# A change to a kernel

A Trainium2 kernel in raw Bass for eight cores. Each change is traced through the code before it is run; then its result is given, and at the end why.

## The reference

~~~python
import jax, jax.numpy as jnp
from jax import lax
import numpy as np
D_MODEL = 1024
BATCH = 4
SEQ = 4096
DEPTH = 1
CHUNK = 64
HEAD_DIM = 64
FOX_HEADS = 8
FOX_WIDTH = FOX_HEADS * HEAD_DIM
SGU_GROUPS = 8
SGU_GROUP_DIM = 64
SGU_WIDTH = SGU_GROUPS * SGU_GROUP_DIM
SGU_LEN = 128
Q_BLOCK = 128
N_BRANCH = 2
D_FF = 4 * D_MODEL
IN_COLS = 3 * FOX_WIDTH + FOX_HEADS + 2 * SGU_WIDTH + N_BRANCH * D_MODEL
EPS = 1e-6
kernel_name = "hybrid_fox_gmlp_gated_block"
def rmsnorm(x, g):
    xf = x.astype(jnp.float32)
    y = xf * lax.rsqrt(jnp.mean(xf * xf, axis=-1, keepdims=True) + EPS)
    return (y * g.astype(jnp.float32)).astype(x.dtype)
def layernorm(x, g, b):
    xf = x.astype(jnp.float32)
    mu = jnp.mean(xf, axis=-1, keepdims=True)
    xc = xf - mu
    y = xc * lax.rsqrt(jnp.mean(xc * xc, axis=-1, keepdims=True) + EPS)
    return (y * g.astype(jnp.float32) + b.astype(jnp.float32)).astype(x.dtype)
def forgetting_attention(q, k, v, logf):
    b, s, h, dh = q.shape
    c = jnp.cumsum(logf, axis=1)
    c_bh = jnp.transpose(c, (0, 2, 1))
    scale = dh ** -0.5
    outs = []
    for i in range(s // Q_BLOCK):
        s0 = i * Q_BLOCK
        e = s0 + Q_BLOCK
        logits = jnp.einsum('bqhd,bkhd->bhqk', q[:, s0:e], k[:, :e]).astype(jnp.float32) * scale
        logits = logits + c_bh[:, :, s0:e, None] - c_bh[:, :, None, :e]
        qpos = s0 + jnp.arange(Q_BLOCK)
        mask = qpos[:, None] >= jnp.arange(e)[None, :]
        logits = jnp.where(mask[None, None], logits, -jnp.inf)
        p = jax.nn.softmax(logits, axis=-1)
        outs.append(jnp.einsum('bhqk,bkhd->bqhd', p.astype(v.dtype), v[:, :e]))
    return jnp.concatenate(outs, axis=1)
def spatial_gating(u, v, ln_g, ln_b, w_s, b_s):
    b, s, _ = v.shape
    v = layernorm(v, ln_g, ln_b)
    vc = v.reshape(b, s // SGU_LEN, SGU_LEN, SGU_GROUPS, SGU_GROUP_DIM)
    chunk_id = jnp.arange(SGU_LEN) // CHUNK
    mask = chunk_id[None, :] <= chunk_id[:, None]
    w = jnp.where(mask[None], w_s, 0)
    mixed = jnp.einsum('gij,bnjgc->bnigc', w, vc) + jnp.transpose(b_s)[None, None, :, :, None]
    return u * mixed.reshape(b, s, SGU_WIDTH)
def setup_inputs(seed: int = 0) -> dict:
    key = jax.random.key(seed)
    ks = jax.random.split(key, 16)
    f32 = jnp.float32
    nrm = lambda k, shape, fan_in: jax.random.normal(k, shape, f32) * (fan_in ** -0.5)
    return {
        "x": jax.random.normal(ks[0], (BATCH, SEQ, D_MODEL), f32),
        "norm1_g": 1.0 + 0.02 * jax.random.normal(ks[1], (DEPTH, D_MODEL), f32),
        "w_in": nrm(ks[2], (DEPTH, D_MODEL, IN_COLS), D_MODEL),
        "b_f": jax.random.uniform(ks[3], (DEPTH, FOX_HEADS), f32, 1.0, 3.0),
        "ln_v_g": 1.0 + 0.02 * jax.random.normal(ks[4], (DEPTH, SGU_WIDTH), f32),
        "ln_v_b": 0.02 * jax.random.normal(ks[5], (DEPTH, SGU_WIDTH), f32),
        "w_sgu": nrm(ks[6], (DEPTH, SGU_GROUPS, SGU_LEN, SGU_LEN), SGU_LEN),
        "b_sgu": 1.0 + 0.1 * jax.random.normal(ks[7], (DEPTH, SGU_GROUPS, SGU_LEN), f32),
        "w_a": nrm(ks[8], (DEPTH, FOX_WIDTH, D_MODEL), FOX_WIDTH),
        "w_b": nrm(ks[9], (DEPTH, SGU_WIDTH, D_MODEL), SGU_WIDTH),
        "w_o": nrm(ks[10], (DEPTH, D_MODEL, D_MODEL), D_MODEL),
        "norm2_g": 1.0 + 0.02 * jax.random.normal(ks[11], (DEPTH, D_MODEL), f32),
        "w_up": nrm(ks[12], (DEPTH, D_MODEL, D_FF), D_MODEL),
        "w_down": nrm(ks[13], (DEPTH, D_FF, D_MODEL), D_FF),
        "normf_g": 1.0 + 0.02 * jax.random.normal(ks[14], (D_MODEL,), f32),
    }
def reference(x, norm1_g, w_in, b_f, ln_v_g, ln_v_b, w_sgu, b_sgu, w_a, w_b, w_o,
              norm2_g, w_up, w_down, normf_g):
    bsz, seq, _ = x.shape
    splits = np.cumsum([FOX_WIDTH, FOX_WIDTH, FOX_WIDTH, FOX_HEADS, SGU_WIDTH, SGU_WIDTH])
    for l in range(DEPTH):
        h = rmsnorm(x, norm1_g[l])
        p = h @ w_in[l]
        q, k, v, f_logit, u, sv, gates = jnp.split(p, splits, axis=-1)
        heads = (bsz, seq, FOX_HEADS, HEAD_DIM)
        logf = jax.nn.log_sigmoid((f_logit + b_f[l]).astype(jnp.float32))
        y_a = forgetting_attention(q.reshape(heads), k.reshape(heads), v.reshape(heads), logf)
        y_a = y_a.reshape(bsz, seq, FOX_WIDTH) @ w_a[l]
        y_b = spatial_gating(jax.nn.gelu(u), jax.nn.gelu(sv), ln_v_g[l], ln_v_b[l],
                             w_sgu[l], b_sgu[l]) @ w_b[l]
        g_a, g_b = jnp.split(gates, N_BRANCH, axis=-1)
        merged = jax.nn.sigmoid(g_a) * y_a + jax.nn.sigmoid(g_b) * y_b
        x = x + merged @ w_o[l]
        h2 = rmsnorm(x, norm2_g[l])
        x = x + jnp.square(jax.nn.relu(h2 @ w_up[l])) @ w_down[l]
    return rmsnorm(x, normf_g)
~~~

## The kernel

This version passes the check below. Parts that the changes do not touch are left out, as marked.

~~~python
import contextlib
from collections import deque
import numpy as np
import concourse.bass as bass
import concourse.mybir as mybir
from concourse.bass_utils import run_bass_kernel_spmd
F32 = mybir.dt.float32
BF16 = mybir.dt.bfloat16
AF = mybir.ActivationFunctionType
ALU = mybir.AluOpType
D = 1024
T = 2048
NH = 8
EPS = 1e-6
NEG = -240000.0
NAUG = 6
NIND = 16
KROWS = 64 + NAUG + NIND
class Buf:
    __slots__ = ("name", "w", "r", "rd", "cnt", "alias")
    def __init__(self, name):
        self.name = name
        self.w = None
        self.r = {}
        self.rd = []
        self.cnt = 0
        self.alias = []
class Op:
    __slots__ = ("eng", "fn", "deps", "sem", "val", "signal", "dma")
    def __init__(self, eng, fn, dma=False):
        self.eng = eng
        self.fn = fn
        self.deps = []
        self.sem = None
        self.val = None
        self.signal = False
        self.dma = dma
class Sched:
    ENGS = ("pe", "act", "dve", "pool", "sp")
    def __init__(self, nc):
        self.nc = nc
        self.ops = {e: [] for e in self.ENGS}
# ... lines 43 to 74 left out
    def op(self, eng, fn, reads=(), writes=()):
        return self._add(Op(eng, fn), reads, writes)
    def dma(self, eng, fn, reads=(), writes=(), sbuf=None):
        o = Op(eng, fn, dma=True)
        o.sem = sbuf
        sbuf.cnt += 1
        o.val = 16 * sbuf.cnt
        return self._add(o, reads, writes)
    def emit(self, stack):
        nc = self.nc
        eng_sem = {e: stack.enter_context(nc.semaphore("s_" + e)) for e in self.ENGS}
        bufsems = {}
        for e in self.ENGS:
            c = 0
            for o in self.ops[e]:
                if o.dma:
                    b = o.sem
                    if id(b) not in bufsems:
                        bufsems[id(b)] = stack.enter_context(nc.semaphore("d_" + b.name))
# ... lines 94 to 123 left out
KB = 1024
OFF_P = 0
OFF_T = 9 * KB
OFF_W = 19 * KB
OFF_HO = 43 * KB
OFF_VP = 75 * KB
OFF_QT = 107 * KB + 512
OFF_KP = 123 * KB + 512
OFF_QP = 139 * KB + 512
OFF_PT = 147 * KB + 512
OFF_X0 = 153 * KB + 512
OFF_X1 = 169 * KB + 512
OFF_SQ = 185 * KB + 512
OFF_HP = 193 * KB + 512
OFF_KS = 201 * KB + 512
OFF_AS = 205 * KB + 512
OFF_MG = OFF_KP
OFF_H2 = 155 * KB + 512
OFF_XR = 187 * KB + 512
ARENA = 207 * KB + 512
C_Q, C_K, C_V, C_F, C_U, C_SV, C_GA, C_GB = 0, 512, 1024, 1536, 1544, 2056, 2568, 3592
CST = 128 * 4
def build():
    nc = bass.Bass("TRN2", target_bir_lowering=False)
    dt_in = lambda n, s: nc.dram_tensor(n, s, F32, kind="ExternalInput").ap()
# ... lines 149 to 166 left out
    out_d = nc.dram_tensor("out", [4, 128, 8 * 512], F32, kind="ExternalOutput").ap()
    scrt_d = nc.dram_tensor("scrt", [4, 128, 4096], BF16, kind="Internal").ap()
    scrk_d = nc.dram_tensor("scrk", [NH * NAUG, 4096], BF16, kind="Internal").ap()
    scrq_d = nc.dram_tensor("scrq", [NH * NAUG, T], BF16, kind="Internal").ap()
    st = contextlib.ExitStack()
    with st:
        S = Sched(nc)
        arena = nc.alloc_sbuf_tensor("arena", [128, ARENA // 4], F32)
# ... lines 175 to 177 left out
        def reg(name, segs, parts=(0, 128)):
            assert name not in Bn, name
            b = Buf(name)
            for n2, (segs2, parts2) in ext.items():
                if parts[0] < parts2[1] and parts2[0] < parts[1]:
                    if any(o1 < o2 + l2 and o2 < o1 + l1 for o1, l1 in segs for o2, l2 in segs2):
                        b.alias.append(Bn[n2])
                        Bn[n2].alias.append(b)
            Bn[name] = b
            ext[name] = (segs, parts)
            return b
        def B(name):
            return Bn[name]
        def at(name, cols, dt, off, bufs=True, parts=(0, 128)):
            nb = cols * (4 if dt == F32 else 2)
            assert off + nb <= ARENA, name
            t = nc.alloc_sbuf_tensor_at(name, [128, cols], dt, offset=base + off)
            if bufs:
                reg(name, [(off, nb)], parts)
            return t
        pcur = [OFF_P]
        def palloc(name, cols, dt):
            nb = (cols * (4 if dt == F32 else 2) + 31) // 32 * 32
            t = at(name, cols, dt, pcur[0])
            pcur[0] += nb
            assert pcur[0] <= OFF_T
            return t
# ... lines 205 to 239 left out
        AK = at("AK", 8 * 48, BF16, sm + 1568)
        AQ = at("AQ", 4 * 48, BF16, sm + 2336)
        WV, WK, WQ = [at(n, 4096, BF16, OFF_W + 8 * KB * i) for i, n in enumerate(("WV", "WK", "WQ"))]
        hown = at("hown", 8 * T, BF16, OFF_HO, False)
        hprev = at("hprev", 8 * 512, BF16, OFF_HP, False)
        for kc in range(8):
# ... lines 246 to 248 left out
        VP = at("VP", 32 * 516, BF16, OFF_VP, False)
# ... lines 250 to 252 left out
        QT = at("QT", 4 * T, BF16, OFF_QT, False)
# ... lines 254 to 265 left out
        PT = [at("PT%d" % i, 1024, BF16, OFF_PT + 2 * KB * i) for i in range(3)]
# ... lines 267 to 271 left out
        for kc in range(8):
# ... lines 273 to 277 left out
        WU, WSV = [at(n, 4096, BF16, OFF_W + 8 * KB * i) for i, n in enumerate(("WU", "WSV"))]
# ... lines 279 to 284 left out
        for I in range(4):
# ... lines 286 to 293 left out
        for dc in range(8):
# ... lines 295 to 299 left out
        for dc in range(8):
# ... lines 301 to 303 left out
        for kc in range(8):
# ... lines 305 to 307 left out
        for kc in range(8):
# ... lines 309 to 319 left out
        pss = nc.alloc_psum_tensor("pss", [128, 8 * 512], F32)
        def ps(b, n=1):
            return pss[:, b * 512:(b + n) * 512]
        PB = []
# ... lines 324 to 328 left out
        def mm(out, lhsT, rhs, start, stop, r, w):
            S.op("pe", lambda e, a=(out, lhsT, rhs, start, stop): e.matmul(a[0], a[1], a[2], start=a[3], stop=a[4]), r, w)
        def act(out, in_, func, r, w, scale=1.0, bias=None):
            if bias is None:
                S.op("act", lambda e, a=(out, in_, func, scale): e.activation(out=a[0], in_=a[1], func=a[2], scale=a[3]), r, w)
            else:
                S.op("act", lambda e, a=(out, in_, func, scale, bias): e.activation(out=a[0], in_=a[1], func=a[2], scale=a[3], bias=a[4]), r, w)
        def acopy(out, in_, r, w):
            S.op("act", lambda e, a=(out, in_): e.copy(a[0], a[1]), r, w)
        def tt(eng, out, in0, in1, op, r, w):
            S.op(eng, lambda e, a=(out, in0, in1, op): e.tensor_tensor(a[0], a[1], a[2], a[3]), r, w)
        def ts(eng, out, in0, s1, s2, op0, op1, r, w):
            S.op(eng, lambda e, a=(out, in0, s1, s2, op0, op1): e.tensor_scalar(a[0], a[1], a[2], a[3], a[4], a[5]), r, w)
        def stt(out, in0, sc, in1, op0, op1, r, w):
            S.op("dve", lambda e, a=(out, in0, sc, in1, op0, op1): e.scalar_tensor_tensor(
                out=a[0], in0=a[1], scalar=a[2], in1=a[3], op0=a[4], op1=a[5]), r, w)
        def cp(eng, out, in_, r, w):
            S.op(eng, lambda e, a=(out, in_): e.tensor_copy(a[0], a[1]), r, w)
        def memset(eng, ap, v, w, r=()):
            S.op(eng, lambda e, a=(ap, v): e.memset(a[0], a[1]), r, w)
        def ld(eng, out, in_, wbuf, r=()):
            S.dma(eng, lambda e, a=(out, in_): e.dma_start(out=a[0], in_=a[1]), r, [wbuf], wbuf)
        order = []
        for I in range(4):
            order += [(1, I), (0, I)]
        def xload(pos, eng="pool"):
            own, I = order[pos]
            src = xown_d if own else xprev_d
            i_ = pos % 2
            for hf in range(4):
                bf = B("xb%d%d" % (i_, hf))
                S.dma(eng, lambda e, a=(xbuf[i_][:, hf * 1024:(hf + 1) * 1024], src[I, :, hf * 1024:(hf + 1) * 1024]): e.dma_start(out=a[0], in_=a[1]),
                      [], [bf], bf if eng == "pool" else Buf("xs%d" % hf))
        memset("dve", epsT[:], EPS, [B("epsT")])
        ld("act", gains[:], gains_d[:, :], B("gains"))
# ... lines 364 to 367 left out
        for i in range(4):
            ld("pool", WV[:, i * 1024:(i + 1) * 1024], wproj_d[0][:, i * 1024:(i + 1) * 1024], B("WV%d" % i), [B("xb03")] if i == 0 else [])
        xload(1)
        ld("pool", WK[:], wproj_d[1], B("WK"))
# ... lines 372 to 390 left out
        def hsl(pos, kc, c0, n):
            own, I = order[pos]
            if own:
                return hown[:, kc * T + I * 512 + c0:kc * T + I * 512 + c0 + n]
            return hprev[:, kc * 512 + c0:kc * 512 + c0 + n]
        def hbuf(pos, kc):
            own, I = order[pos]
            return B("ho%d_%d" % (kc, I)) if own else B("hp%d" % kc)
        ring = [6, 7, 0, 1, 2, 3, 4, 5]
        rk = [0]
        def fbank():
            b = ring[rk[0] % len(ring)]
            rk[0] += 1
            return b
        PASS = 0.2155
        late = deque()
        def later(n, fn):
            late.append([n, fn])
        def flush_late():
            while late:
                late.popleft()[1]()
        def sq_q(pos):
            i_ = pos % 2
            def mk(kc):
                return (0.0, lambda: act(sq[:, kc * 512:(kc + 1) * 512], xbuf[i_][:, kc * 512:(kc + 1) * 512], AF.Square,
                                         [B("xb%d%d" % (i_, kc // 2))], [B("sq%d" % kc)]))
            return [mk(kc) for kc in range(8)]
        rdone, fdone = set(), set()
        def rms_q(pos):
            i_ = pos % 2
            c = {}
            def q(j):
                if j == 0:
                    c["b"] = fbank()
                pb = c["b"]
                for kc in range(4 * j, 4 * j + 4):
                    mm(ps(pb), onesb[:], sq[:, kc * 512:(kc + 1) * 512], kc == 0, kc == 7, [B("sq%d" % kc), B("onesb")], [PB[pb]])
                if j == 1:
                    def fin():
                        act(rstd[i_][:], ps(pb), AF.Ln, [PB[pb], B("epsT")], [B("rstd%d" % i_)], scale=1.0 / 1024.0, bias=epsT[:, 0:1])
                        act(rstd[i_][:], rstd[i_][:], AF.Exp, [B("rstd%d" % i_)], [B("rstd%d" % i_)], scale=-0.5)
                        rdone.add(pos)
                    later(1, fin)
            return [(4 * PASS, lambda: q(0)), (4 * PASS, lambda: q(1))]
        def stt_q(pos):
            i_ = pos % 2
            def mk(kc):
                return (0.0, lambda: stt_1(pos, kc))
            return [mk(kc) for kc in range(8)]
        def stt_1(pos, kc):
            i_ = pos % 2
            while pos not in rdone:
                late.popleft()[1]()
            stt(hsl(pos, kc, 0, 512), xbuf[i_][:, kc * 512:(kc + 1) * 512], g1(kc), rstd[i_][:], ALU.mult, ALU.mult,
                                         [B("xb%d%d" % (i_, kc // 2)), B("rstd%d" % i_), B("gains")], [hbuf(pos, kc)])
        def unit_q(mms, evict):
            c = {}
            def q(j):
                if j == 0:
                    c["b"] = fbank()
                for kc in range(4 * j, 4 * j + 4):
                    mms(c["b"], kc)
                if j == 1:
                    evict(c["b"])
            return [(4 * PASS, lambda: q(0)), (4 * PASS, lambda: q(1))]
        def v_q(pos, blk):
            own, I = order[pos]
            gb = (4 * own + I) * 4 + blk
            def mms(pv, kc):
                mm(ps(pv), hsl(pos, kc, blk * 128, 128), WV[:, kc * 512:(kc + 1) * 512], kc == 0, kc == 7, [hbuf(pos, kc), B("WV%d" % (kc // 2))], [PB[pv]])
            def evict(pv):
                pv4 = ps(pv).rearrange("p (q e d) -> p q e d", e=2, d=64)
                cp("dve", VP4[:, gb, :, 0:64], pv4[:, :, 0, :], [PB[pv]], [B("VP%d" % gb)])
                cp("dve", VP4[:, gb, :, 65:129], pv4[:, :, 1, :], [PB[pv]], [B("VP%d" % gb)])
            return unit_q(mms, evict)
        def f_q(pos):
            own, I = order[pos]
            ci = 4 * own + I
            def q():
                pb = fbank()
                for blk in range(4):
                    for kc in range(8):
                        mm(pss[:, pb * 512 + blk * 8:pb * 512 + blk * 8 + 8], hsl(pos, kc, blk * 128, 128), wf[:, kc * 8:(kc + 1) * 8],
                           kc == 0, kc == 7, [hbuf(pos, kc), B("wf")], [PB[pb]])
                tt("dve", zt[:], pss[:, pb * 512:pb * 512 + 32], bfb[:], ALU.add, [PB[pb], B("bfb")], [B("zt")])
                def fin():
                    act(et[:], zt[:], AF.Exp, [B("zt")], [B("et")], scale=-1.0)
                    act(spt_all[:, ci * 32:(ci + 1) * 32], et[:], AF.Ln, [B("et")], [B("spt%d" % ci)], bias=1.0)
                    fdone.add(pos)
                later(2, fin)
            return [(0.85, q)]
        ksn = [0]
        def kq_q(pos, p, isq):
            own, I = order[pos]
            ci = 4 * own + I
            wt, wn = (WQ, "WQ") if isq else (WK, "WK")
            def mms(pb, kc):
                mm(ps(pb), wt[:, kc * 512 + p * 128:kc * 512 + (p + 1) * 128], hsl(pos, kc, 0, 512), kc == 0, kc == 7, [hbuf(pos, kc), B(wn)], [PB[pb]])
            def evict(pb):
                if isq:
                    cp("dve", QT[:, p * T + I * 512:p * T + (I + 1) * 512], ps(pb), [PB[pb]], [B("QT%d_%d" % (p, I))])
                else:
                    ki = ksn[0] % 4
                    ksn[0] += 1
                    cp("dve", kst[ki][:], ps(pb), [PB[pb]], [B("kst%d" % ki)])
                    S.dma("sp", lambda e, a=(scrt_d[p, :, ci * 512:(ci + 1) * 512], kst[ki][:]): e.dma_start(out=a[0], in_=a[1]),
                          [B("kst%d" % ki)], [B("scrt%d_%d" % (p, ci))], B("kst%d" % ki))
            return unit_q(mms, evict)
        SPA = [B("spt%d" % i) for i in range(8)]
        sp3 = spt_all[:, :].rearrange("p (b h) -> p b h", h=8)
# ... lines 501 to 503 left out
        def fin_tot(c):
            def q():
                while 2 * c not in fdone or 2 * c + 1 not in fdone:
                    late.popleft()[1]()
                pb = fbank()
                for h in range(8):
                    mm(pss[0:32, pb * 512 + h:pb * 512 + h + 1], sp3[:, :, h], onesf[:, 0:1], True, True, SPA + [B("onesf")], [PB[pb]])
                cp("dve", totT[0:32, :], pss[0:32, pb * 512:pb * 512 + 8], [PB[pb]], [B("totT")])
                t_b = totT[0:32, :].unsqueeze(1).broadcast_to([32, 4, 8])
                for o in range(2):
                    b0 = 16 * o + 4 * c
                    tt("dve", xfin[0:32, o * 32:(o + 1) * 32].rearrange("p (b h) -> p b h", h=8),
                       bexp[0:32, b0:b0 + 4].unsqueeze(2).broadcast_to([32, 4, 8]), t_b, ALU.mult, [B("bexp"), B("totT")], [B("xfin")])
            return [(0.5, q)]
        def fin_cum(c):
            def q():
                pb = fbank()
                o = pss[:, pb * 512:pb * 512 + 64]
                mm(o, trif[:], spo[:, :, c * 32:(c + 1) * 32], True, False, [B("trif"), B("spt%d" % c), B("spt%d" % (4 + c))], [PB[pb]])
                mm(o, onesf[0:32, :], xfin[0:32, :], False, True, [B("onesf"), B("xfin")], [PB[pb]])
                cp("dve", hia[:], o, [PB[pb]], [B("hia")])
                tt("dve", r1a[:], o, hia[:], ALU.subtract, [PB[pb], B("hia")], [B("r1a")])
                cp("dve", loa[:], r1a[:], [B("r1a")], [B("loa")])
                tt("dve", r2a[:], r1a[:], loa[:], ALU.subtract, [B("r1a"), B("loa")], [B("r2a")])
                cp("dve", lo2a[:], r2a[:], [B("r2a")], [B("lo2a")])
                for j, (tb, tn) in enumerate(((hia, "hia"), (loa, "loa"), (lo2a, "lo2a"))):
                    v = tb[:, :].rearrange("p (b h) -> p b h", h=8)
                    cp("dve", AK4[:, :, :, 3 + j], v, [B(tn)], [B("AK")])
                    ts("dve", AQ4[:, :, :, j], v[:, 4:8, :], -8.0, None, ALU.mult, ALU.bypass, [B(tn)], [B("AQ")])
            return [(0.5, q)]
        ac = [0]
        def fin_tr(c, kind):
            def q():
                pb = fbank()
                sg = ac[0] % 2
                ac[0] += 1
                src, sn, b0 = (AQ, "AQ", 0) if kind == 2 else (AK, "AK", 4 * kind)
                for b4 in range(4):
                    mm(pss[0:48, pb * 512 + b4 * 128:pb * 512 + (b4 + 1) * 128], src[:, (b0 + b4) * 48:(b0 + b4 + 1) * 48], identb[:], True, True,
                       [B(sn), B("identb")], [PB[pb]])
                cp("dve", astg[sg][0:48, :], pss[0:48, pb * 512:(pb + 1) * 512], [PB[pb]], [B("astg%d" % sg)])
                if kind == 2:
                    dst, dB = scrq_d[:, c * 512:(c + 1) * 512], B("scrq%d" % c)
                else:
                    ci = 4 * kind + c
                    dst, dB = scrk_d[:, ci * 512:(ci + 1) * 512], B("scrk%d" % ci)
                S.dma("sp", lambda e, a=(dst, astg[sg][0:48, :]): e.dma_start(out=a[0], in_=a[1]), [B("astg%d" % sg)], [dB], B("astg%d" % sg))
            return [(0.3, q)]
        def headload(n):
            I, h = divmod(n, NH)
            kb, p, r0 = n % 2, h // 2, 64 * (h % 2)
            w = 512 * (I + 1)
            o2 = lambda ap: ap.rearrange("p (o t) -> p o t", o=2)[:, :, 0:w]
            cs = [o * 4 + i for o in range(2) for i in range(I + 1)]
            qs = slice(I * 512, (I + 1) * 512)
            ld("sp", o2(KpT[kb][0:64, :]), o2(scrt_d[p, r0:r0 + 64, :]), B("Kd%d" % kb), [B("scrt%d_%d" % (p, ci)) for ci in cs])
            ld("sp", QpT[kb][0:64, qs], QT[r0:r0 + 64, p * T + I * 512:p * T + (I + 1) * 512], B("Qd%d" % kb), [B("QT%d_%d" % (p, I))])
            ld("sp", o2(KpT[kb][64:64 + NAUG, :]), o2(scrk_d[h * NAUG:(h + 1) * NAUG, :]), B("Ka%d" % kb), [B("scrk%d" % ci) for ci in cs])
            ld("sp", QpT[kb][64:64 + NAUG, qs], scrq_d[h * NAUG:(h + 1) * NAUG, qs], B("Qa%d" % kb), [B("scrq%d" % I)])
        def lg_q(dc, I, j):
            li = (dc * 4 + I) * 2 + j
            wg = Wg[dc % 2]
            def mms(pb, kc):
                mm(ps(pb), wg[:, j * 1024 + kc * 128:j * 1024 + (kc + 1) * 128], hown[:, kc * T + I * 512:kc * T + (I + 1) * 512], kc == 0, kc == 7,
                   [B("Wg%d" % (dc % 2)), B("ho%d_%d" % (kc, I))], [PB[pb]])
            def evict(pb):
                cp("dve", lg[li][:], ps(pb), [PB[pb]], [B("lg%d" % li)])
            return unit_q(mms, evict)
        def gload(dc):
            ld("pool", Wg[dc % 2][:], wmrg_d[dc][:, 1024:3072], B("Wg%d" % (dc % 2)))
        def sv_q(b):
            I, q_ = divmod(b, 4)
            def mms(pb, kc):
                mm(ps(pb), hown[:, kc * T + b * 128:kc * T + (b + 1) * 128], WSV[:, kc * 512:(kc + 1) * 512], kc == 0, kc == 7,
                   [B("ho%d_%d" % (kc, I)), B("WSV")], [PB[pb]])
            def evict(pb):
                gt, gB = g32[b % 4], B("g32%d" % (b % 4))
                s6, s6B, b4 = st6[b % 2], B("st6%d" % (b % 2)), b % 4
                act(gt[:], ps(pb), AF.Gelu, [PB[pb]], [gB])
                S.op("dve", lambda e, a=(s6[:, 0:6], gt[:]): e.bn_stats(a[0], a[1]), [gB], [s6B])
                S.op("dve", lambda e, a=(mv[b4][:, 0:2], s6[:, 0:6]): e.bn_aggr(a[0], a[1]), [s6B], [B("mv%d" % b4)])
                ts("dve", tv[b4][:], mv[b4][:, 1:2], EPS, None, ALU.add, ALU.bypass, [B("mv%d" % b4)], [B("tv%d" % b4)])
                tt("pool", rsv[b4][:], tv[b4][:], mhalf[:], ALU.pow, [B("tv%d" % b4), B("mhalf")], [B("rsv%d" % b4)])
                def nrm():
                    ts("dve", gt[:], gt[:], mv[b4][:, 0:1], rsv[b4][:, 0:1], ALU.subtract, ALU.mult, [gB, B("mv%d" % b4), B("rsv%d" % b4)], [gB])
                    tt("pool", vln[b4][:], gt[:], lng[:], ALU.mult, [gB, B("lng")], [B("vln%d" % b4)])
                    vdone.add(b)
                later(4, nrm)
            return unit_q(mms, evict)
        vdone = set()
        def u_q(n):
            I, cc = divmod(n, 4)
            def mms(pb, kc):
                mm(ps(pb), WU[:, kc * 512 + cc * 128:kc * 512 + (cc + 1) * 128], hown[:, kc * T + I * 512:kc * T + (I + 1) * 512],
                   kc == 0, kc == 7, [B("WU"), B("ho%d_%d" % (kc, I))], [PB[pb]])
            def evict(pb):
                act(uT[:, cc * T + I * 512:cc * T + (I + 1) * 512], ps(pb), AF.Gelu, [PB[pb]], [B("uT%d_%d" % (I, q_)) for q_ in range(4)])
            return unit_q(mms, evict)
        def mix_q(b):
            def q():
                while b not in vdone:
                    late.popleft()[1]()
                pb = fbank()
                vl, vB = vln[b % 4], B("vln%d" % (b % 4))
                i2 = 0
                for g in range(8):
                    pr, gp = g // 2, g % 2
                    mm(pss[gp * 64:(gp + 1) * 64, pb * 512 + pr * 128:pb * 512 + (pr + 1) * 128], vl[:, g * 64:(g + 1) * 64],
                       wsTb[:, g * 128:(g + 1) * 128], True, True, [vB, B("wsTb")], [PB[pb]])
                tt("dve", stmp[i2][:], ps(pb), bsT[:], ALU.add, [PB[pb], B("bsT")], [B("stmp%d" % i2)])
                uv = uT[:, :].rearrange("p (c t) -> p c t", t=T)[:, :, b * 128:(b + 1) * 128]
                uB = B("uT%d_%d" % (b // 4, b % 4))
                tt("dve", uv, stmp[i2][:, :].rearrange("p (c t) -> p c t", t=128), uv, ALU.mult, [B("stmp%d" % i2), uB], [uB])
            return [(0.6, q)]
        def bias2():
            pb = fbank()
            for g in range(8):
                pr, gp = g // 2, g % 2
                mm(pss[gp * 64:(gp + 1) * 64, pb * 512 + pr * 128:pb * 512 + (pr + 1) * 128], onesb[:, 0:64], wsTb[:, g * 128:(g + 1) * 128], True, True,
                   [B("onesb"), B("wsTb")], [PB[pb]])
            for pr in range(4):
                stt(bsT[:, pr * 128:(pr + 1) * 128], pss[:, pb * 512 + pr * 128:pb * 512 + (pr + 1) * 128], lnbT[:, pr:pr + 1], bsT[:, pr * 128:(pr + 1) * 128],
                    ALU.mult, ALU.add, [PB[pb], B("lnbT"), B("bsT")], [B("bsT")])
        def bundle(dc):
            if dc < NLG:
                ld("pool", Ws[dc][:], wmrg_d[dc][:, 0:1024], B("Ws%d" % dc))
            else:
                ld("pool", Wb[dc % 2][:], wmrg_d[dc], B("Wb%d" % (dc % 2)))
        NLG = 3
        def weave(qs, pieces, per):
            out, pieces = [], list(pieces)
            for q in qs:
                out.append(q)
                out += pieces[:per]
                pieces = pieces[per:]
            return out + pieces
        def step_fill(it):
            if it[0] > 0.0 and late:
                for l_ in late:
                    l_[0] -= 1
                rest = []
                while late:
                    l_ = late.popleft()
                    if l_[0] <= 0:
                        l_[1]()
                    else:
                        rest.append(l_)
                late.extend(rest)
            it[1]()
            return it[0]
        def run(qs):
            for it in qs:
                step_fill(it)
        def ev(fn):
            return [(0.0, fn)]
        def small_loads():
            ld("pool", wsTb[:], wsT_d[:, :], B("wsTb"))
            ld("sp", lng[:], lnv_d[0:1, :].broadcast_to([128, 512]), B("lng"))
            ld("sp", lnbT[:], lnbT_d[:, :], B("lnbT"))
            ld("sp", bsT[:], bsgu_d[:, :], B("bsT"))
        def warm(n):
            pb = fbank()
            for _ in range(n):
                mm(ps(pb), PT[0][:, 0:128], PT[0][:, 0:512], True, True, [B("PT0")], [PB[pb]])
        warm(16)
        run(sq_q(0) + rms_q(0))
        flush_late()
        run(stt_q(0))
        xload(2)
        warm(12)
        vb = [fbank() for _ in range(4)]
        for kc in range(8):
# ... lines 676 to 678 left out
        for blk in range(4):
            pv4 = ps(vb[blk]).rearrange("p (q e d) -> p q e d", e=2, d=64)
            for e in range(2):
                cp("dve", VP4[:, 16 + blk, :, 65 * e:65 * e + 64], pv4[:, :, e, :], [PB[vb[blk]]], [B("VP%d" % (16 + blk))])
        run(f_q(0))
        warm(32)
        run(sq_q(1) + rms_q(1))
        flush_late()
        run(stt_q(1))
        xload(3)
        warm(8)
        run(v_q(1, 0) + v_q(1, 1) + f_q(1) + v_q(1, 2) + fin_tot(0) + v_q(1, 3))
        run(kq_q(0, 0, False) + fin_cum(0) + kq_q(1, 0, False) + kq_q(0, 1, False) + fin_tr(0, 0) + kq_q(0, 2, False) + fin_tr(0, 1) + fin_tr(0, 2))
        run(kq_q(0, 0, True))
        headload(0)
        headload(1)
        run(kq_q(0, 3, False) + kq_q(1, 1, False))
        ring[:] = [5, 6, 7, 4]
        run(weave(kq_q(1, 2, False) + kq_q(1, 3, False), sq_q(2), 2))
        run(kq_q(0, 1, True) + rms_q(2))
        run(weave(kq_q(0, 2, True) + kq_q(0, 3, True), stt_q(2), 2))
        flush_late()
        ring[:] = [5, 6, 7]
        def chunk_list(c):
            o, e = 2 * c, 2 * c + 1
            qs = []
            if c == 1:
                qs += weave(kq_q(o, 0, False) + kq_q(o, 0, True), sq_q(e), 2)
                qs += ev(lambda: xload(o + 2))
                qs += f_q(o) + rms_q(e)
                qs += weave(v_q(o, 0) + v_q(o, 1) + v_q(o, 2) + kq_q(o, 1, False), stt_q(e), 1)
# ... lines 710 to 714 left out
            if c < 3:
                qs += ev(lambda: xload(e + 2))
            qs += vs.pop(0)
            qs += f_q(e)
            qs += kq_q(e, 0, False)
            vs += [v_q(e, blk) for blk in range(4)]
            qs += vs.pop(0)
            qs += fin_tot(c)
            qs += vs.pop(0)
            qs += fin_cum(c)
            qs += vs.pop(0)
            qs += kq_q(o, 1, False) if c > 1 else []
            for kind in range(3):
                qs += fin_tr(c, kind)
                if vs:
                    qs += vs.pop(0)
            while vs:
                qs += vs.pop(0)
            qs += [("ready", c)]
            t1 = kq_q(e, 1, False) + kq_q(o, 1, True) + [("pair", (c, 1))]
            if c < 3:
# ... lines 736 to 742 left out
                if c < 2:
                    qs += ev(lambda: xload(o + 4))
                qs += kq_q(e, 3, False)
                qs += rms_q(e + 2)
            else:
                qs += t1 + kq_q(o, 2, False) + kq_q(e, 2, False) + kq_q(o, 2, True) + [("pair", (c, 2))]
                qs += kq_q(o, 3, False) + kq_q(e, 3, False) + kq_q(o, 3, True)
                qs += [("pair", (c, 3))]
            return qs
        def lg_list():
            qs = []
            for dc in range(NLG):
                for I in range(4):
                    for j in range(2):
                        qs += lg_q(dc, I, j)
                if dc + 2 < NLG:
                    qs += ev(lambda dc=dc: gload(dc + 2))
                if dc == 0:
                    qs += ev(lambda: memset("pool", wsTb[64:128, :].rearrange("p (g i) -> p g i", i=128)[:, :, 0:64], 0.0, [B("wsTb")], [B("wsTb")]))
                    qs += ev(lambda: (ld("pool", WU[:], wproj_d[3], B("WU")), ld("pool", WSV[:], wproj_d[4], B("WSV"))))
            return qs
        fill = deque()
        for c in range(1, 4):
            fill.extend(chunk_list(c))
            if c == 1:
                fill.extend(ev(small_loads))
            fill.append(("win", c))
        fill.extend(lg_list())
        fill.append(("win", 4))
        done = set()
        def pop_fill():
            it = fill.popleft()
            if isinstance(it[0], str):
                done.add(it)
                return 0.0
            return step_fill(it)
        def ensure(marker):
            while marker not in done:
                pop_fill()
        def slab(blk, h):
            b0 = blk * 516 + (h // 2) * 129 + 64 * (h % 2)
            return VP[:, b0:b0 + 65]
        steps = []
        for n in range(4 * NH):
            I = n // NH
# ... lines 788 to 793 left out
            for gi, g in enumerate(gl):
                steps.append((n, g, gi, gi == len(gl) - 1, 2 if gi < len(gl) - 1 else 1))
        G = len(steps)
        def emit_S(k):
            n, g, gi, last, nb = steps[k]
            I = n // NH
            if gi == 0:
                if n % NH == 0 and I > 0:
                    ensure(("ready", I))
            kb = n % 2
            for j, q0, bi, co, dg in g:
                pb = 2 * (k % 2) + bi
                w = 512 - q0
                mm(pss[:, pb * 512 + co:pb * 512 + co + w], KpT[kb][0:KROWS, j * 128:(j + 1) * 128],
                   QpT[kb][0:KROWS, I * 512 + q0:(I + 1) * 512], True, not dg,
                   [B(n_ + "%d" % kb) for n_ in ("Kd", "Ka", "Ki", "Qd", "Qa", "Qi")], [PB[pb]])
                if dg:
                    mm(pss[:, pb * 512 + co:pb * 512 + co + 128], identb[:], trimaskb[:], False, True,
                       [B("identb"), B("trimaskb")], [PB[pb]])
        def emit_E(k):
            n, g, gi, last, nb = steps[k]
            sb = 2 * (k % 2)
            act(PT[k % 3][:, 0:512 * nb], ps(sb, nb), AF.Exp, [PB[sb + i] for i in range(nb)], [B("PT%d" % (k % 3))], scale=0.125)
        pend = []
        def emit_PV(k):
# ... lines 819 to 827 left out
            if last:
                e = h % 2
                ri, yi = n % 2, (n // 2) % 2
                y3 = pss[:, yb * 512:yb * 512 + 260].rearrange("p (q c) -> p q c", c=65)
                dc_, d0 = (0, 1) if e else (64, 0)
                S.op("dve", lambda e_, a=(rec[ri][:, :], y3[:, :, dc_]): e_.reciprocal(a[0], a[1]), [PB[yb]], [B("rec%d" % ri)])
                tt("dve", yst[yi][:, :].rearrange("p (q c) -> p q c", c=128)[:, :, 64 * e:64 * e + 64], y3[:, :, d0:d0 + 64],
                   rec[ri][:, :].unsqueeze(2).broadcast_to([128, 4, 64]), ALU.mult, [PB[yb], B("rec%d" % ri)], [B("yst%d" % yi)])
                if e:
                    def tr():
                        p = h // 2
                        tb = fbank()
                        for qb in range(4):
                            mm(pss[:, tb * 512 + qb * 128:tb * 512 + (qb + 1) * 128], yst[yi][:, qb * 128:(qb + 1) * 128], identb[:], True, True,
                               [B("yst%d" % yi), B("identb")], [PB[tb]])
                        cp("dve", yaT[:, p * T + I * 512:p * T + (I + 1) * 512], ps(tb), [PB[tb]], [B("ya%d_%d" % (p, I))])
                    pend.append((k + 2, tr))
        wsum = [0.0] * 4
        for s_ in steps:
            wsum[s_[0] // NH] += 0.94 if s_[4] == 2 else 0.52
        cost_w, cur, wi = [0.0] * 4, 0.0, 0
        for it in fill:
            if it[0] == "win":
                cost_w[wi] = cur
                wi += 1
                cur = 0.0
            elif not isinstance(it[0], str):
                cur += it[0]
        frac = [1.0, 1.0, 1.0, 0.93]
        emit_S(0)
        emit_S(1)
        acc = 0.0
        for k in range(G):
            n, g, gi, last, nb = steps[k]
            I, h = divmod(n, NH)
            emit_E(k)
            acc += cost_w[I] / wsum[I] / frac[I] * (0.94 if nb == 2 else 0.52)
            while fill and acc > 0.0 and not (fill[0] == ("win", I + 1) and I < 3):
                acc -= pop_fill()
            if I < 3 and fill and fill[0] == ("win", I + 1):
                acc = min(acc, 0.0)
# ... lines 869 to 879 left out
            for p_ in [p_ for p_ in pend if p_[0] <= k]:
                pend.remove(p_)
                p_[1]()
            if k + 1 < G and steps[k + 1][0] // NH != I:
                ensure(("win", I + 1))
                acc = 0.0
                if I == 2:
                    gload(0)
                    gload(1)
        while fill:
            pop_fill()
        flush_late()
        while pend:
            pend.pop(0)[1]()
        ring[:] = [0, 1, 2, 3, 5, 6, 7, 4]
        rk[0] = 0
        for dc in range(NLG + 2):
            bundle(dc)
        run(ev(bias2))
        for b in range(16):
            run(sv_q(b) + u_q(b))
            if b >= 3 and b % 4 == 3:
                run(mix_q(b - 3))
            elif b >= 4 and b % 4 < 3:
                run(mix_q(b // 4 * 4 - 3 + b % 4))
        mk_ = [0]
        def merge_unit(dc, I):
            st_ = dc < NLG
            wt, wB = (Ws[dc], B("Ws%d" % dc)) if st_ else (Wb[dc % 2], B("Wb%d" % (dc % 2)))
            p0 = 4 * (mk_[0] % 2)
            k2 = mk_[0] % 4
            mk_[0] += 1
            if not st_:
                for j in range(2):
                    for kc in range(8):
                        mm(ps(p0 + 2 + j), wt[:, 1024 + j * 1024 + kc * 128:1024 + j * 1024 + (kc + 1) * 128], hown[:, kc * T + I * 512:kc * T + (I + 1) * 512],
                           kc == 0, kc == 7, [wB, B("ho%d_%d" % (kc, I))], [PB[p0 + 2 + j]])
            for kc in range(4):
                mm(ps(p0), wt[:, kc * 128:(kc + 1) * 128], yaT[:, kc * T + I * 512:kc * T + (I + 1) * 512], kc == 0, kc == 3,
                   [wB, B("ya%d_%d" % (kc, I))], [PB[p0]])
            for kc in range(4):
                mm(ps(p0 + 1), wt[:, 512 + kc * 128:512 + (kc + 1) * 128], uT[:, kc * T + I * 512:kc * T + (I + 1) * 512], kc == 0, kc == 3,
                   [wB] + [B("uT%d_%d" % (I, q_)) for q_ in range(4)], [PB[p0 + 1]])
            for j in range(2):
                li = (dc * 4 + I) * 2 + j
                if st_:
                    act(sig[k2][j][:], lg[li][:], AF.Sigmoid, [B("lg%d" % li)], [B("sig%d%d" % (k2, j))])
                else:
                    act(sig[k2][j][:], ps(p0 + 2 + j), AF.Sigmoid, [PB[p0 + 2 + j]], [B("sig%d%d" % (k2, j))])
            for j in range(2):
                tt("dve", sig[k2][j][:], sig[k2][j][:], ps(p0 + j), ALU.mult, [B("sig%d%d" % (k2, j)), PB[p0 + j]], [B("sig%d%d" % (k2, j))])
            tt("pool", mergedT[:, dc * T + I * 512:dc * T + (I + 1) * 512], sig[k2][0][:], sig[k2][1][:], ALU.add,
               [B("sig%d0" % k2), B("sig%d1" % k2)], [B("mg%d_%d" % (dc, I))])
        merge_unit(0, 0)
        merge_unit(0, 1)
        run(mix_q(13) + mix_q(14))
        merge_unit(0, 2)
        run(mix_q(15))
        merge_unit(1, 0)
        merge_unit(1, 1)
        merge_unit(1, 2)
        merge_unit(0, 3)
        merge_unit(1, 3)
        for dc in range(2, 8):
            if dc == 3:
                for i in range(2):
                    ld("pool", Wo[:, i * 4096:(i + 1) * 4096], wo_d[i], B("Wo%d" % i))
            for I in range(4):
                merge_unit(dc, I)
            if dc >= NLG and dc + 2 < 8:
                bundle(dc + 2)
        def ffn_load(e8):
            s = e8 % 2
            ld("pool", fup[s][:], wup_d[e8], B("fup%d" % s))
            ld("pool", fdn[s][:], wdn_d[e8], B("fdn%d" % s))
        def xsl(kc, I):
            return x1T[:, kc * T + I * 512:kc * T + (I + 1) * 512]
        def normA(I):
            for kc in range(8):
                act(sq2[:, kc * 512:(kc + 1) * 512], xsl(kc, I), AF.Square, [B("x1_%d_%d" % (kc, I))], [B("sq2_%d" % kc)], scale=1.0 / 32.0)
        def normB_pieces(I, gfn, dst_fn, dstB_fn, post=None):
            def pre():
                for kc in range(8):
                    mm(ps(7), onesb[:], sq2[:, kc * 512:(kc + 1) * 512], kc == 0, kc == 7, [B("sq2_%d" % kc), B("onesb")], [PB[7]])
                act(rs2[:], ps(7), AF.Ln, [PB[7], B("epsT")], [B("rs2")], bias=epsT[:, 0:1])
                act(rs2[:], rs2[:], AF.Exp, [B("rs2")], [B("rs2")], scale=-0.5)
            def mk(kc):
                def piece():
                    stt(dst_fn(kc), xsl(kc, I), gfn(kc), rs2[:], ALU.mult, ALU.mult, [B("x1_%d_%d" % (kc, I)), B("rs2"), B("gains")], [dstB_fn(kc)])
                    if post is not None:
                        post(kc)
                return piece
            return [pre] + [mk(kc) for kc in range(8)]
        def rms2_pieces(I):
            return normB_pieces(I, g2, lambda kc: h2T[:, kc * T + I * 512:kc * T + (I + 1) * 512], lambda kc: B("h2_%d_%d" % (kc, I)))
        ffn_load(0)
        k = 0
        for I in range(4):
            pcs = rms2_pieces(I - 1) if I >= 1 else []
            for dc in range(8):
                pb = k % 7
                xr, xrB = xres[k % 7], B("xres%d" % (k % 7))
                k += 1
                ld("sp", xr[:], xown_d[I, :, dc * 512:(dc + 1) * 512], xrB)
                for kc in range(8):
                    mm(ps(pb), Wo[:, kc * 1024 + dc * 128:kc * 1024 + (dc + 1) * 128], mergedT[:, kc * T + I * 512:kc * T + (I + 1) * 512],
                       kc == 0, kc == 7, [B("Wo%d" % (kc // 4)), B("mg%d_%d" % (kc, I))], [PB[pb]])
                tt("dve", xsl(dc, I), ps(pb), xr[:], ALU.add, [PB[pb], xrB], [B("x1_%d_%d" % (dc, I))])
                if pcs:
                    pcs.pop(0)()
            while pcs:
                pcs.pop(0)()
            normA(I)
        NF = 32
        def ffn_up(n):
            e8, I = divmod(n, 4)
            s = e8 % 2
            a2 = n % 2
            for fc in range(4):
                for kc in range(8):
                    mm(ps(fc), fup[s][:, kc * 512 + fc * 128:kc * 512 + (fc + 1) * 128], h2T[:, kc * T + I * 512:kc * T + (I + 1) * 512],
                       kc == 0, kc == 7, [B("fup%d" % s), B("h2_%d_%d" % (kc, I))], [PB[fc]])
                act(rl[a2][:, fc * 512:(fc + 1) * 512], ps(fc), AF.Relu, [PB[fc]], [B("rl%d_%d" % (a2, fc))])
                tt("pool", aT[a2][:, fc * 512:(fc + 1) * 512], rl[a2][:, fc * 512:(fc + 1) * 512], rl[a2][:, fc * 512:(fc + 1) * 512], ALU.mult,
                   [B("rl%d_%d" % (a2, fc))], [B("aT%d_%d" % (a2, fc))])
        def ffn_down(n, mid=None):
            mid = list(mid) if mid else []
            e8, I = divmod(n, 4)
            s = e8 % 2
            a2 = n % 2
            for dc in range(8):
                pb = 4 + dc % 4
                for fc in range(4):
                    mm(ps(pb), fdn[s][:, fc * 1024 + dc * 128:fc * 1024 + (dc + 1) * 128], aT[a2][:, fc * 512:(fc + 1) * 512],
                       fc == 0, fc == 3, [B("fdn%d" % s), B("aT%d_%d" % (a2, fc))], [PB[pb]])
                tt("dve", xsl(dc, I), ps(pb), xsl(dc, I), ALU.add, [PB[pb], B("x1_%d_%d" % (dc, I))], [B("x1_%d_%d" % (dc, I))])
                if mid:
                    mid.pop(0)()
        ocnt = [0]
        def final_pieces(I):
            def post(kc):
                oi = ocnt[0] % 4
                S.dma("sp", lambda e, a=(out_d[I, :, kc * 512:(kc + 1) * 512], ostg[oi][:]): e.dma_start(out=a[0], in_=a[1]),
                      [B("ostg%d" % oi)], [], B("ostg%d" % oi))
                ocnt[0] += 1
            return normB_pieces(I, gf, lambda kc: ostg[ocnt[0] % 4][:], lambda kc: B("ostg%d" % (ocnt[0] % 4)), post=post)
        ffn_load(1)
        ffn_up(0)
        for pc in rms2_pieces(3):
            pc()
        for n in range(NF):
            if n + 1 < NF:
                ffn_up(n + 1)
            rest = final_pieces(n - 29) if n >= 29 else []
            ffn_down(n, mid=rest[:8])
            for pc in rest[8:]:
                pc()
            if n % 4 == 3 and n // 4 + 2 < 8:
                ffn_load(n // 4 + 2)
            if n >= 28:
                normA(n - 28)
        for pc in final_pieces(3):
            pc()
        for i in range(4):
            S.op("sp", None, (), [B("ostg%d" % i)])
        S.emit(st)
    return nc
def _consts():
    ident = np.eye(128, dtype=np.float32)
    tri = np.triu(np.ones((128, 128), np.float32))
    ones = np.ones((128, 128), np.float32)
    trimask = np.where(np.arange(128)[:, None] <= np.arange(128)[None, :], 0.0, NEG).astype(np.float32)
    return [ident, tri, ones, trimask]
def _blocks(r):
    own = sorted([4 * j + (0 if r == 0 else 1) for j in range(8)] + [4 * j + (3 if r == 0 else 2) for j in range(8)])
    oth = sorted(set(range(32)) - set(own))
    return own, oth
def make_in_maps(x, norm1_g, w_in, b_f, ln_v_g, ln_v_b, w_sgu, b_sgu, w_a, w_b, w_o, norm2_g, w_up, w_down, normf_g):
# ... lines 1058 to 1067 left out
    common = {
# ... lines 1069 to 1072 left out
        "gains": f(g3), "lnbT": f(f(ln_v_b)[0].reshape(4, 128).T), "b_f": f(np.tile(f(b_f).reshape(1, 8), (1, 4))), "lnv": f(ln_v_g).reshape(1, 512),
# ... lines 1074 to 1080 left out
    for c in range(8):
        b, r = c // 2, c % 2
        own, oth = _blocks(r)
        def gat(blks):
            xt = np.concatenate([x[b, g * 128:(g + 1) * 128, :] for g in blks], axis=0)
            return f(xt.reshape(4, 512, 8, 128).transpose(0, 3, 2, 1).reshape(4, 128, 8 * 512))
        glob = np.array(oth + own)
        before = (glob[:, None] < glob[None, :]).astype(np.float32)
# ... lines 1089 to 1093 left out
        m.update({"xprev": gat(oth), "xown": gat(own), "bexp": f(np.tile(before, (1, 8))), "kind": kind, "qind": qind})
        maps.append(m)
    return maps
_NC_CACHE = {}
# ... lines 1098 to 1106 left out
        own, _ = _blocks(r)
# ... lines 1108 to 1112 left out
~~~

## The check

Each version is built for the chip and then run in the instruction-level simulator with its race detector on. The run must end, and the outputs must be finite and agree with the reference within bounds. A version can fail by a data race, a semaphore race, a deadlock, NaN or inf, wrong values, a read of memory that it has not written, or a refusal by the build. The simulator fills memory that was never written with NaN and refuses most reads of bytes that still belong to an earlier tile.

## Change 1, to the kernel above

~~~diff
--- before.py
+++ after.py
@@ -443,16 +443,16 @@
                 late.popleft()[1]()
             stt(hsl(pos, kc, 0, 512), xbuf[i_][:, kc * 512:(kc + 1) * 512], g1(kc), rstd[i_][:], ALU.mult, ALU.mult,
                                          [B("xb%d%d" % (i_, kc // 2)), B("rstd%d" % i_), B("gains")], [hbuf(pos, kc)])
-        def unit_q(mms, evict):
+        def unit_q(mms, evict, nq=2):
             c = {}
             def q(j):
                 if j == 0:
                     c["b"] = fbank()
-                for kc in range(4 * j, 4 * j + 4):
+                for kc in range(8 // nq * j, 8 // nq * (j + 1)):
                     mms(c["b"], kc)
-                if j == 1:
+                if j == nq - 1:
                     evict(c["b"])
-            return [(4 * PASS, lambda: q(0)), (4 * PASS, lambda: q(1))]
+            return [(8 // nq * PASS, lambda j=j: q(j)) for j in range(nq)]
         def v_q(pos, blk):
             own, I = order[pos]
             gb = (4 * own + I) * 4 + blk
@@ -568,7 +568,7 @@
                    [B("Wg%d" % (dc % 2)), B("ho%d_%d" % (kc, I))], [PB[pb]])
             def evict(pb):
                 cp("dve", lg[li][:], ps(pb), [PB[pb]], [B("lg%d" % li)])
-            return unit_q(mms, evict)
+            return unit_q(mms, evict, 4)
         def gload(dc):
             ld("pool", Wg[dc % 2][:], wmrg_d[dc][:, 1024:3072], B("Wg%d" % (dc % 2)))
         def sv_q(b):
@@ -853,7 +853,7 @@
                 cur = 0.0
             elif not isinstance(it[0], str):
                 cur += it[0]
-        frac = [1.0, 1.0, 1.0, 0.93]
+        frac = [1.0, 1.0, 1.0, 1.0]
         emit_S(0)
         emit_S(1)
         acc = 0.0
@@ -889,15 +889,18 @@
         while fill:
             pop_fill()
         flush_late()
+        ring[:] = [0, 1, 2, 3, 5, 6, 7, 4]
+        rk[0] = 0
+        run(ev(bias2))
+        run(sv_q(0))
         while pend:
             pend.pop(0)[1]()
-        ring[:] = [0, 1, 2, 3, 5, 6, 7, 4]
-        rk[0] = 0
         for dc in range(NLG + 2):
             bundle(dc)
-        run(ev(bias2))
         for b in range(16):
-            run(sv_q(b) + u_q(b))
+            run(u_q(b))
+            if b + 1 < 16:
+                run(sv_q(b + 1))
             if b >= 3 and b % 4 == 3:
                 run(mix_q(b - 3))
             elif b >= 4 and b % 4 < 3:
@@ -906,7 +909,7 @@
         def merge_unit(dc, I):
             st_ = dc < NLG
             wt, wB = (Ws[dc], B("Ws%d" % dc)) if st_ else (Wb[dc % 2], B("Wb%d" % (dc % 2)))
-            p0 = 4 * (mk_[0] % 2)
+            p0 = 2 * (mk_[0] % 4) if st_ else 4 * (mk_[0] % 2)
             k2 = mk_[0] % 4
             mk_[0] += 1
             if not st_:
@@ -930,16 +933,11 @@
                 tt("dve", sig[k2][j][:], sig[k2][j][:], ps(p0 + j), ALU.mult, [B("sig%d%d" % (k2, j)), PB[p0 + j]], [B("sig%d%d" % (k2, j))])
             tt("pool", mergedT[:, dc * T + I * 512:dc * T + (I + 1) * 512], sig[k2][0][:], sig[k2][1][:], ALU.add,
                [B("sig%d0" % k2), B("sig%d1" % k2)], [B("mg%d_%d" % (dc, I))])
+        run(mix_q(13) + mix_q(14))
         merge_unit(0, 0)
-        merge_unit(0, 1)
-        run(mix_q(13) + mix_q(14))
-        merge_unit(0, 2)
         run(mix_q(15))
-        merge_unit(1, 0)
-        merge_unit(1, 1)
-        merge_unit(1, 2)
-        merge_unit(0, 3)
-        merge_unit(1, 3)
+        for dc, I in ((0, 1), (0, 2), (1, 0), (1, 1), (1, 2), (0, 3), (1, 3)):
+            merge_unit(dc, I)
         for dc in range(2, 8):
             if dc == 3:
                 for i in range(2):
@@ -985,10 +983,8 @@
                     mm(ps(pb), Wo[:, kc * 1024 + dc * 128:kc * 1024 + (dc + 1) * 128], mergedT[:, kc * T + I * 512:kc * T + (I + 1) * 512],
                        kc == 0, kc == 7, [B("Wo%d" % (kc // 4)), B("mg%d_%d" % (kc, I))], [PB[pb]])
                 tt("dve", xsl(dc, I), ps(pb), xr[:], ALU.add, [PB[pb], xrB], [B("x1_%d_%d" % (dc, I))])
-                if pcs:
+                for _ in range((0, 1, 1, 2, 1, 2, 1, 1)[dc] if pcs else 0):
                     pcs.pop(0)()
-            while pcs:
-                pcs.pop(0)()
             normA(I)
         NF = 32
         def ffn_up(n):
@@ -1025,8 +1021,10 @@
             return normB_pieces(I, gf, lambda kc: ostg[ocnt[0] % 4][:], lambda kc: B("ostg%d" % (ocnt[0] % 4)), post=post)
         ffn_load(1)
         ffn_up(0)
-        for pc in rms2_pieces(3):
+        pcs = rms2_pieces(3)
+        for pc in pcs[:5]:
             pc()
+        pcs = pcs[5:]
         for n in range(NF):
             if n + 1 < NF:
                 ffn_up(n + 1)
@@ -1034,6 +1032,8 @@
             ffn_down(n, mid=rest[:8])
             for pc in rest[8:]:
                 pc()
+            while pcs:
+                pcs.pop(0)()
             if n % 4 == 3 and n // 4 + 2 < 8:
                 ffn_load(n // 4 + 2)
             if n >= 28:
~~~

### Trace

1. The hunks in order.
 - `unit_q` gains `nq=2`: kc ranges, eviction index and cost per quantum.
 - `lg_q` passes 4. It touches one fill bank, `Wg`, `ho`, `lg`.
 - `frac[3]` goes from 0.93 to 1.0, which is fill pacing in window 4.
 - After the attention, the ring reset, `bias2` and `sv_q(0)` move ahead of the `pend` drain and the `bundle` loads. These touch banks 0, 1, 2, `wsTb`, `bsT`, `g32[0]`, `st6[0]`, `yst`, `yaT`.
 - The loop over b becomes u_q(b), sv_q(b+1), mix. It touches `vln[b%4]`, `g32[b%4]`, `mv`, `uT`.
 - `merge_unit` takes `p0 = 2 * (mk_[0] % 4)` for dc < 3.
 - The merges and mixes 13 to 15 are reordered.
 - The norm pieces in the Wo loop follow a table (`sq2`, `rs2`, bank 7, `h2T`).
 - Four pieces of `rms2_pieces(3)` move behind `ffn_down(0)`.

2. `unit_q` by hand. With nq=2, `8 // nq * j` is 4j, so kc 0..3 and 4..7; eviction is at j=1 and the cost is 4*PASS, as before. With nq=4 the ranges are 0-1, 2-3, 4-5, 6-7, eviction is at j=3 and the cost is 2*PASS. `lambda j=j` binds each j. Start falls on kc 0 and stop on kc 7. The tuples still hold a float first, so the cost sum over `fill` works.

3. Can another user take the open bank of an `lg_q` unit? During attention the ring is [5,6,7]. The open unit holds one; `tr()` is the only other printed `fbank` caller during window 4, and the list there holds only lg units, a zero-cost memset and zero-cost loads. A collision needs three further `fbank` calls before the unit ends. `tr` comes once per two heads. Window 4 costs 24*1.724 = 41.4, spread evenly over eight heads, so about 5.2 per head: roughly three units per head, six per `tr`. At most one `tr` falls inside a unit, and it gets a different bank. Scores use banks 0 to 3 (`2 * (k % 2) + bi`). The bank set by `yb` is in the left-out part of `emit_PV`, but the changed hunks do not alter it.

4. Slower pacing may leave fill at the end of the loop. `while fill: pop_fill()` drains it, so all 24 `lg` tiles, the `wsTb` memset and the `WU`/`WSV` loads are recorded before `bias2` and `sv_q(0)`. The reads of `wsTb`, `bsT`, `lnbT` and `WSV` each have a writer recorded earlier under the same name.

5. The moved `pend` drain. After the reset, `bias2` takes bank 0, `sv_q(0)` bank 1 and the last `tr` bank 2. Each matmul names `PB[...]` as a write and each reader names it as a read, so reuse after the last scores' Exp is visible to the dependency code. The body of `_add` is left out, but every touched buffer is named here.

6. Could `sv_q(0)` destroy `yst` before the delayed `tr` reads it? It writes `g32[0]`, `st6[0]`, `mv[0]`, `tv[0]`, `rsv[0]`; `vln[0]` comes by `later(4, nrm)`. No positive-cost item runs between that and the drain, so `vln[0]` is written after `tr`. An overlap of `g32[0]` with `yst` would be recorded as ordered and still destroy what `tr` has to read, because order does not preserve content. The placements of `yst` and `g32` are in left-out lines. Nothing printed shows an overlap; this remains a residual risk. `yaT` has to coexist with the SGU tiles in the old version too, since it is read in the merges.

7. `bundle` is now after `sv_q(0)`. The old version loaded `Ws`/`Wb` first, then wrote all `g32` and `vln`, and used the weights in the merges. Those tiles were live together already, so they cannot share live bytes without breaking the earlier version. `pend` still precedes `bundle`.

8. The `vln` ring of 4, since sv now runs one block ahead. At b=3: u_q(3), sv_q(4), mix_q(0). Does nrm(4) write `vln[0]` before mix_q(0) reads it? The evict of sv_q(4) queues it with count 4; `step_fill` for mix_q(0) lowers it to 3, and `vdone` holds 0, so the while loop pops nothing. At b=4, u_q(4) lowers it to 2 and 1, and the first quantum of sv_q(5) runs nrm(4), after mix_q(0). Then mix_q(1) reads `vln[1]` while nrm(5) is queued at 3.

9. Middle trip b=7: sv_q(8) queues nrm(8), then mix_q(4) reads `vln[0]`, holding block 4. At b=8, mix_q(5) runs with nrm(9) queued. At b=14, mix_q(11) reads `vln[3]` with nrm(15) queued. Last trip b=15: u_q(15) brings that count from 3 to 1, and mix_q(12) takes it to 0, so nrm(15) runs just before mix_q(12), which reads `vln[0]`. mix_q(13), (14), (15) find slots 1, 2, 3 with blocks 13, 14, 15. The order is tight by exactly one block and holds on every trip.

10. `g32[0]` is rewritten by the evict of sv_q(4), while nrm(0) ran by sv_q(1); it is the same for later blocks. `mv`, `tv` and `rsv` follow. `uT`: mix_q(0) at b=3 follows u_q(0..3); mix_q(12) at b=15 follows u_q(12..15). The first sv is outside the loop and `b + 1 < 16` covers 1..15, so all 16 are issued once.

11. `merge_unit` banks. For dc < 3, mk 0,1,2,3 give p0 0,2,4,6 and use p0 and p0+1 up to 7; p0+2 is touched only under `if not st_`. There are twelve such units, so dc=3 begins at mk=12, p0=0, banks 0..3, all named in PB. The largest bank is 7.

12. Merge order: (0,0) needs mixes 0 to 3, (0,1) 4 to 7, (0,2) 8 to 11, (0,3) 12 to 15; all precede. The mixes now come earlier relative to the `mergedT` writes than before, so overlays are no worse. Units (0..1, 0..3) all appear once.

13. The Wo loop table (0,1,1,2,1,2,1,1) sums to 9 and the list has 1 + 8 pieces. Running pops are 0,1,2,4,5,7,8,9, so none pops an empty list and all finish before `normA(I)` rewrites `sq2`. For I=0 the list is empty and the count is 0. `pre` uses bank 7, while `pb = k % 7` stays within 0..6.

14. `rms2_pieces(3)`: pre and kc 0..3 run first, kc 4..7 after `ffn_down(0)`. Before that only `ffn_up(0)` and `ffn_up(1)` run, reading I=0 and I=1. `h2` for I=3 is first read by `ffn_up(3)`, issued at n=2. `x1` for I=3 is first changed by `ffn_down(3)`, and `rs2` is next written by the final pieces at n=29. The late pieces read correct values.

15. Weighing. Rings, piece counts, banks and `vln` timing close by printed lines. The riskiest new access is the early rotation of `vln`, closed by `later(4, nrm)` and the one-step decrement in `step_fill`. The one open place is the hidden layout of `yst` against `g32[0]`. The forecast is a pass.

Verdict before the run: it passes the check (chance of passing: 87 in 100).

### Result

The version passed the check. It also gave the right result on a Trainium2 chip.

## Why change 1 passed

A near version gave wrong values:

~~~text
output 0 (4, 4096, 1024): relative error 3.567e-01 (under 2e-2 is asked for); farthest at (1, 723, 57): 1.9443467855453491 for -0.8717852234840393
~~~

From that version to this one:

~~~diff
--- before.py
+++ after.py
@@ -892,16 +892,14 @@
         ring[:] = [0, 1, 2, 3, 5, 6, 7, 4]
         rk[0] = 0
-        for dc in range(NLG, NLG + 2):
-            bundle(dc)
         run(ev(bias2))
-        run(sv_q(0) + sv_q(1))
+        run(sv_q(0))
         while pend:
             pend.pop(0)[1]()
-        for dc in range(NLG):
+        for dc in range(NLG + 2):
             bundle(dc)
         for b in range(16):
             run(u_q(b))
-            if b + 2 < 16:
-                run(sv_q(b + 2))
+            if b + 1 < 16:
+                run(sv_q(b + 1))
             if b >= 3 and b % 4 == 3:
                 run(mix_q(b - 3))
@@ -936,7 +934,8 @@
             tt("pool", mergedT[:, dc * T + I * 512:dc * T + (I + 1) * 512], sig[k2][0][:], sig[k2][1][:], ALU.add,
                [B("sig%d0" % k2), B("sig%d1" % k2)], [B("mg%d_%d" % (dc, I))])
-        for b in (13, 14, 15):
-            run(mix_q(b))
-        for dc, I in ((0, 0), (0, 1), (0, 2), (1, 0), (1, 1), (1, 2), (0, 3), (1, 3)):
+        run(mix_q(13) + mix_q(14))
+        merge_unit(0, 0)
+        run(mix_q(15))
+        for dc, I in ((0, 1), (0, 2), (1, 0), (1, 1), (1, 2), (0, 3), (1, 3)):
             merge_unit(dc, I)
         for dc in range(2, 8):
~~~

The easiest place to break is the four-slot ring `vln[b % 4]`. `mix_q(b)` runs three blocks behind `u_q(b)`, and its guard `while b not in vdone` proves only that block b was once normalised, not that its slot still holds it. The passing loop issues `sv_q(b + 1)`. At b=3, `later(4, nrm)` queues nrm(4), and `step_fill` for mix_q(0) lowers its count to 3. nrm(4) writes `vln[0]` only at b=4, in the first quantum of sv_q(5), after the read.

The near version issued `sv_q(b + 2)`. There nrm(4) is queued at b=2. The two quanta of u_q(3) and the two of sv_q(5) bring the count to 0, so `vln[0]` holds block 4 before mix_q(0) reads it. Dependencies order that overwrite correctly, so the result is finite and wrong, as the message says (3.567e-01). The farthest point, sequence 723 of batch 1, lies in global block 5, own block 2 of the r=1 core. In the near loop nrm(6) runs in the first quantum of sv_q(7), before mix_q(2) reads `vln[2]`.

This rule comes from the code. The near version also loaded `bundle(NLG)` and `bundle(NLG + 1)`, and issued `sv_q(1)`, which writes `g32[1]`, before the `pend` drain. The buffer placements are not printed, so a second contribution from that is not excluded; it is not run alone.

The trace in hindsight. Steps 8 and 9 decided it: they recount the `later(4, nrm)` countdown at b=3, 4, 7, 8, 14 and 15 and place each `vln` write after the read of the old block. The near run confirms that this one-block margin is real. Step 6 left the placement of `yst` against `g32[0]` open, on left-out lines. The pass and the correct chip result show no harmful overlap in this order, though not the layout itself. Step 3 left `yb` to the hidden part of `emit_PV`; the pass settles it for this version. Steps 13 and 14 recount correctly: the table sums to 9, and I=3 of `h2T` is first read by `ffn_up(3)`, issued at n=2.

To carry over. When a producer is moved ahead of a consumer over a ring, add its lead to the consumer's lag, include any deferred write, and compare with the slot count. A "done" set or recorded dependencies do not show that the slot still holds the block wanted.
